# A change to a kernel

A Trainium2 kernel in raw Bass. Each change is traced through the code before it is run; then its result is given, and at the end why.

## The inputs

From the reference program:

~~~python
D_MODEL = 1024
BATCH = 1
SEQ = 512
DEPTH = 1
N_META = 16
BLOCK = 128
LEAD = BLOCK
FOX_HD = 64
FOX_HEADS = D_MODEL // FOX_HD
FOX_W = FOX_HEADS * FOX_HD
RET_HEADS = 4
RET_DK = D_MODEL // (2 * RET_HEADS)
RET_DV = 2 * RET_DK
RET_QK = RET_HEADS * RET_DK
RET_V = RET_HEADS * RET_DV
D_FF = ((8 * D_MODEL // 3 + 127) // 128) * 128
IN_SIZES = (FOX_W, FOX_W, FOX_W, FOX_HEADS, RET_QK, RET_QK, RET_V, RET_V, D_MODEL, D_MODEL)
N_IN = sum(IN_SIZES)
IN_SPLITS = [int(s) for s in np.cumsum(IN_SIZES)[:-1]]
EPS = 1e-6
GN_EPS = 1e-5
ROPE_BASE = 10000.0
FORGET_BIAS_INIT = 3.0
NEG = -1e30
_first_inputs = first_inputs
_narrow_inputs = first_inputs
CHUNK = 64
EPS_2 = 1e-5
N_BRANCH = 2
GMLP_BLOCK = 128
GMLP_WIDTH = 1024
GMLP_GROUPS = 8
GMLP_GDIM = GMLP_WIDTH // GMLP_GROUPS
SSM_INNER = 2 * D_MODEL
SSM_HEAD_DIM = 64
SSM_HEADS = SSM_INNER // SSM_HEAD_DIM
SSM_GROUPS = 4
SSM_HPG = SSM_HEADS // SSM_GROUPS
SSM_STATE = 128
SSM_CONV = 4
SSM_CHUNK = CHUNK
def setup_inputs(seed=0):
    out = dict(first_inputs(seed))
    for name, value in second_inputs(seed + 1).items():
        if name != "x":
            out[name + "_2"] = value
    for name, value in third_inputs(seed + 2).items():
        if name != "x":
            out[name + "_3"] = value
    return out
def setup_inputs(seed=0):
    import zlib
    import numpy as np
    out = dict(_drawn_inputs(seed))
    spreads = {}
    factors = {}
    for name, (base, spread) in spreads.items():
        noise = np.random.default_rng([zlib.crc32(name.encode()), seed]).standard_normal(out[name].shape)
        drawn = base * np.exp(spread * noise) if base else spread * noise
        out[name] = jnp.asarray(drawn.astype(out[name].dtype))
    for name, factor in factors.items():
        out[name] = (out[name] * factor).astype(out[name].dtype)
    return out
~~~

## The kernel

This version passes the check below. Parts that the changes do not touch are left out, as marked.

~~~python
from contextlib import ExitStack
import numpy as np
import concourse.bass as bass
from concourse import mybir
F32 = mybir.dt.float32
ALU = mybir.AluOpType
ACT = mybir.ActivationFunctionType
AX = mybir.AxisListType
P = 128
T = 512
META = 16
TM = T + META
HEAD_ROWS = 32
HALF = TM // 2
NT = T // P
D = 1024
KD = D // P
FF = 2816
KF = FF // P
WEIGHT_SLOTS = 4
# ... lines 21 to 23 left out
def cols(buf, start, width, rows=P, row0=0):
    if isinstance(start, int):
        return buf[row0:row0 + rows, start:start + width]
    return buf[row0:row0 + rows, bass.ds(start, width)]
def steps(eng, n, unroll):
    rounds = n // unroll
# ... lines 30 to 48 left out
    def take(self, total):
        entry = self.free.pop(0)
        signal = Signal(entry[0], entry[1])
        self.free.append([entry[0], entry[1] + total])
        return signal
class Chain:
    def __init__(self, eng, signal, before=0):
        self.eng, self.sem, self.before, self.n = eng, signal, before, 0
# ... lines 57 to 61 left out
class Product:
    def __init__(self, stream, weights, kt, slots, columns, width, ksplit=1):
        self.stream, self.kt, self.slots, self.columns, self.width, self.ksplit = stream, kt, slots, columns, width, ksplit
        self.view = weights.rearrange("(k p) n -> p k n", p=P)
        self.parts = len(columns(0))
        self.first = stream.slots_planned
# ... lines 68 to 77 left out
    def slot(self, u):
        s = self.slot_of(u)
        return self.stream.ring[:, s * SLOT:s * SLOT + self.kt * self.width].rearrange("p (k n) -> p k n", n=self.width)
# ... lines 81 to 92 left out
    def send_rest(self, eng):
        rounds = self.slots // WEIGHT_SLOTS
# ... lines 95 to 103 left out
    def wait_full(self, pe, i, u):
        s = self.slot_of(u)
        pe.wait_ge(self.stream.full[s], CREDIT + self.loads[s] + (i + 1) * 16 * self.parts)
    def done(self, group):
        return self.stream.used, CREDIT + self.first + (group + 1) * self.ksplit
class WeightStream:
    def __init__(self, nc, ctx):
        self.ring = ctx.enter_context(nc.sbuf_tensor("weight_ring", [P, WEIGHT_SLOTS * SLOT], F32))
        self.full = [ctx.enter_context(nc.semaphore(f"weight_slot_full_{s}")) for s in range(WEIGHT_SLOTS)]
        self.used = ctx.enter_context(nc.semaphore("weight_slots_used"))
        self.loads = [0] * WEIGHT_SLOTS
        self.slots_planned = 0
        self.plans = []
        self.at = 0
    def run(self, eng, ahead=True):
# ... lines 119 to 128 left out
class Kernel:
    def __init__(self, nc, ctx):
        self.nc = nc
        self.sems = Semaphores(nc, ctx, 40)
        self.stream = WeightStream(nc, ctx)
        self.ps = ctx.enter_context(nc.psum_tensor("psum", [P, 8 * T], F32))
        self.ctx = ctx
    def bank(self, b, width=T, rows=P, at=0):
        return self.ps[0:rows, b * T + at:b * T + at + width]
    def sb(self, ctx, name, width, rows=P):
        return ctx.enter_context(self.nc.sbuf_tensor(name, [rows, width], F32))
def halves(K, pair, ct, rows=P):
# ... lines 141 to 144 left out
def product_t(K, plan, src, stride, col_tiles, evacuated, meta=False, rows=P, banks=0):
    def program(pe):
        per = WEIGHT_SLOTS // plan.ksplit
        for i, k, u in steps(pe, plan.slots, WEIGHT_SLOTS):
            part, pair = u % plan.ksplit, (u // plan.ksplit) % 2
# ... lines 150 to 166 left out
def product_n(K, plan, src, stride, width, evacuated, meta=False):
    def program(pe):
        for i, k, u in steps(pe, plan.slots, WEIGHT_SLOTS):
            pair = u % 2
# ... lines 171 to 182 left out
            last.then_inc(K.stream.used, 1)
    return program
def rmsnorm_t(K, x, out, stride, gain, eps, meta=False):
# ... lines 186 to 189 left out
    with ExitStack() as ctx:
        r = K.sb(ctx, f"rms_scale_{nc.next_id()}", TM)
        block = ctx.enter_context(nc.Block())
        @block.scalar
        def _(act):
            for j in range(KD):
                c = slice(j * stride, j * stride + width)
                act.activation(out[:, c], x[:, c], ACT.Square).then_inc(squared.h, 1)
            act.wait_ge(*shifted(1))
            act.activation(r[:, 0:width], r[:, 0:width], ACT.Sqrt).then_inc(rooted.h, 1)
# ... lines 200 to 209 left out
        def _(dve):
            dve.wait_ge(*summed(1))
            dve.tensor_scalar(r[:, 0:width], K.ps[:, 0:width], 1.0 / D, eps, ALU.mult, ALU.add).then_inc(shifted.h, 1)
# ... lines 213 to 219 left out
def swiglu(K, u, stride, x, up, down, meta=False):
# ... lines 221 to 224 left out
    with ExitStack() as ctx:
        hidden = K.sb(ctx, f"ffn_hidden_{nc.next_id()}", KF * width)
        gated = K.sb(ctx, f"ffn_gate_{nc.next_id()}", 2 * width)
        block = ctx.enter_context(nc.Block())
        @block.sync
        def _(sync):
            K.stream.run(sync)
            K.stream.run(sync)
        @block.tensor
        def _(pe):
            product_t(K, up, u, stride, 2, [products], meta)(pe)
            pe.wait_ge(*products(up.groups))
            product_t(K, down, hidden, width, 1, [added], meta)(pe)
        @block.scalar
        def _(act):
            for i, k, s in steps(act, up.groups, WEIGHT_SLOTS):
                pair = s % 2
                act.wait_ge(*up.done(k))
                act.wait_ge(*products(k - 1))
                gate = gated[:, pair * width:(pair + 1) * width]
                if meta:
                    act.activation(split(gate), halves(K, pair, 0), ACT.Silu).then_inc(silus.h, 1)
                else:
                    act.activation(gate, K.bank(2 * pair), ACT.Silu).then_inc(silus.h, 1)
        @block.vector
        def _(dve):
            for i, k, s in steps(dve, up.groups, WEIGHT_SLOTS):
                pair = s % 2
# ... lines 253 to 259 left out
            for i, k, s in steps(dve, down.groups, WEIGHT_SLOTS):
                pair = s % 2
                dve.wait_ge(*down.done(k))
# ... lines 263 to 267 left out
def head_norm_t(K, tiles, tables, eps):
# ... lines 269 to 275 left out
    with ExitStack() as ctx:
# ... lines 277 to 280 left out
        block = ctx.enter_context(nc.Block())
# ... lines 282 to 284 left out
        def _(sync):
            sync.dma_start(gather[:, :], tables["head_gather"]).then_inc(landed.h, 16)
            sync.dma_start(scatter[:, :], tables["head_scatter"]).then_inc(landed.h, 16)
        @block.scalar
        def _(act):
            for k in range(0, n, 2):
                if k >= PLACES:
                    act.wait_ge(*summed(k - PLACES + 1))
                act.activation(square_of(k), tiles[k][0], ACT.Square).then_inc(squared[0].h, 1)
            act.wait_ge(*shifted(1))
            act.activation(r[:, 0:full], r[:, 0:full], ACT.Sqrt).then_inc(rooted.h, 1)
# ... lines 296 to 319 left out
        def _(dve):
            for k in range(1, n, 2):
                if k >= PLACES:
                    dve.wait_ge(*summed(k - PLACES + 1))
                dve.tensor_tensor(square_of(k), tiles[k][0], tiles[k][0], ALU.mult).then_inc(squared[1].h, 1)
            dve.wait_ge(*summed(n))
            dve.tensor_scalar(r[:, 0:full], K.ps[0:HEAD_ROWS, 0:full], 1.0 / 64, eps, ALU.mult, ALU.add).then_inc(shifted.h, 1)
# ... lines 327 to 336 left out
def load_vectors(K, rows):
    nc = K.nc
    total = sum(n for _, _, n in rows)
    tiles = -(-total // P)
    K.vectors = K.sb(K.ctx, "vector_columns", tiles * P)
    K.column = {}
    pieces, at = [], 0
    for name, src, n in rows:
        K.column[name] = at
        done = 0
# ... lines 347 to 354 left out
        block = ctx.enter_context(nc.Block())
        @block.sync
        def _(sync):
            sync.wait_ge(*cleared(1))
            for t, r, src, n in pieces:
                sync.dma_start(rows_sb[r:r + n, t * P:(t + 1) * P], src).then_inc(landed.h, 16)
        @block.tensor
        def _(pe):
            pe.wait_ge(*landed(16 * len(pieces)))
            for t in range(tiles):
                last = pe.transpose(K.bank(t // 4, P, P, (t % 4) * P), rows_sb[:, t * P:(t + 1) * P], K.ident[:, :])
            last.then_inc(turned.h, 1)
        @block.vector
        def _(dve):
            dve.memset(rows_sb[:, :], 0.0).then_inc(cleared.h, 1)
            dve.wait_ge(*turned(1))
            dve.tensor_copy(K.vectors[:, :], K.ps[:, 0:tiles * P])
def vector(K, name):
    return lambda j=0: cols(K.vectors, K.column[name] + j, 1)
def load_x(K, x, meta, buf, stride):
    nc = K.nc
    landed, turned, copied = K.sems.take(32), K.sems.take(KD), K.sems.take(KD)
    with ExitStack() as ctx:
        rows = K.sb(ctx, "x_rows", NT * D)
        meta_rows = K.sb(ctx, "meta_rows", D, META)
        block = ctx.enter_context(nc.Block())
        @block.sync
        def _(sync):
            sync.dma_start(rows[:, :].rearrange("p (t d) -> p t d", d=D), x.rearrange("(t p) d -> p t d", p=P))\
                .then_inc(landed.h, 16)
            sync.dma_start(meta_rows[:, :], meta).then_inc(landed.h, 16)
        @block.tensor
        def _(pe):
            pe.wait_ge(*landed(32))
            for j in range(KD):
                pe.wait_ge(*copied(j - 1))
                b = 2 * (j % 2)
                for t in range(NT):
                    pe.transpose(K.bank(b, P, P, t * P), rows[:, t * D + j * P:t * D + (j + 1) * P], K.ident[:, :])
                pe.transpose(K.bank(b + 1, META), meta_rows[:, j * P:(j + 1) * P], K.ident[0:META, 0:META])\
                    .then_inc(turned.h, 1)
        @block.vector
        def _(dve):
            for j in range(KD):
# ... lines 399 to 405 stand in the diff
        block = ctx.enter_context(nc.Block())
        @block.tensor
        def _(pe):
            for j in range(tiles):
# ... lines 410 to 416 stand in the diff
            for j in range(tiles):
                dve.wait_ge(*turned(j + 1))
                dve.tensor_copy(dst[:, j * T:(j + 1) * T], K.bank(j % 2)).then_inc(copied.h, 1)
def project_t(K, plan, src, stride, dst, dst_stride, meta=False, func=None, bias=None, rows=P, col_tiles=2,
              ring_follows=True):
    nc = K.nc
    read = K.sems.take(plan.groups)
    with ExitStack() as ctx:
        block = ctx.enter_context(nc.Block())
        @block.sync
        def _(sync):
            K.stream.run(sync, ring_follows)
        @block.tensor
        def _(pe):
            product_t(K, plan, src, stride, col_tiles, [read], meta, rows)(pe)
        @block.scalar
        def _(act):
            for i, k, u in steps(act, plan.groups, WEIGHT_SLOTS):
                pair = u % 2
                act.wait_ge(*plan.done(k))
# ... lines 437 to 445 left out
def project_n(K, plan, src, stride, dst, width, total, meta_dst=None, func=None):
    nc = K.nc
    read = K.sems.take(plan.groups)
    with ExitStack() as ctx:
        block = ctx.enter_context(nc.Block())
        @block.sync
        def _(sync):
            K.stream.run(sync)
        @block.tensor
        def _(pe):
            product_n(K, plan, src, stride, width, [read], meta_dst is not None)(pe)
        @block.scalar
        def _(act):
            for i, k, u in steps(act, plan.groups, WEIGHT_SLOTS):
                pair = u % 2
                act.wait_ge(*plan.done(k))
# ... lines 462 to 464 left out
                if meta_dst is not None:
                    last = act.activation(cols(meta_dst, k * width, width, META), K.bank(4 + pair, width, META), ACT.Copy)
                last.then_inc(read.h, 1)
def add_product(K, plan, src, stride, x, x_stride):
    nc = K.nc
    added = K.sems.take(plan.groups)
    with ExitStack() as ctx:
        block = ctx.enter_context(nc.Block())
        @block.sync
        def _(sync):
            K.stream.run(sync)
        @block.tensor
        def _(pe):
            product_t(K, plan, src, stride, 2, [added])(pe)
        @block.vector
        def _(dve):
            for i, k, u in steps(dve, plan.groups, WEIGHT_SLOTS):
                dve.wait_ge(*plan.done(k))
                for ct in range(2):
# ... lines 484 to 491 stand in the diff
        @block.sync
        def _(sync):
            K.stream.run(sync)
            K.stream.run(sync)
        @block.tensor
        def _(pe):
# ... lines 498 to 513 stand in the diff
                last.then_inc(weighed.h, 1)
                dve.wait_ge(*weighed(k + 1))
                dve.wait_ge(*first(plan_a.groups))
                for ct in range(2):
                    a, b = cols(gate_a, (k * 2 + ct) * T, T), cols(gate_b, (k * 2 + ct) * T, T)
                    last = dve.tensor_tensor(a, a, b, ALU.add)
                last.then_inc(summed.h, 1)
# ... lines 521 to 524 left out
def forget_sums(K, plan, u, bias, ncB):
# ... lines 526 to 529 left out
    H = FOX_HEADS
    with ExitStack() as ctx:
# ... lines 532 to 534 left out
        block = ctx.enter_context(nc.Block())
        @block.sync
        def _(sync):
            sync.dma_start(b[:, :], bias.rearrange("(h a) -> h a", a=1)).then_inc(bias_landed.h, 16)
            K.stream.run(sync)
# ... lines 540 to 550 left out
        def _(dve):
            chain = Chain(dve, own)
            dve.wait_ge(*plan.done(0))
# ... lines 554 to 556 left out
            chain(dve.tensor_scalar(z[:, 0:META], K.bank(1, META, H, HALF - META), b[:, 0:1], -1.0, ALU.add, ALU.mult))
# ... lines 558 to 563 left out
            for h in range(H):
                dve.wait_ge(*spread(h - 1))
                dve.tensor_scalar(row[:, (h % 2) * TM:(h % 2 + 1) * TM], sums[:, :], K.ident[0:H, h:h + 1], None, ALU.mult)\
                   .then_inc(picked.h, 1)
        @block.scalar
        def _(act):
            act.wait_ge(*own(4))
            act.activation(a[:, :], a[:, :], ACT.Exp).then_inc(act_own.h, 1)
            act.wait_ge(*act_own(1))
            act.activation(a[:, :], a[:, :], ACT.Ln, bias=1.0).then_inc(act_own.h, 1)
            for h in range(H):
# ... lines 575 to 593 stand in the diff
        stat = [K.sb(ctx, f"fox_stat_{a}", 4) for a in range(4)]
# ... lines 595 to 639 stand in the diff
                            .then_inc(weighed.h, 1)
        @block.vector
        def _(dve):
            with dve.Fori(0, rounds) as r:
                for s in range(n + 3):
                    if s < n:
                        a, h, i = S[s]
                        b, Ls, st = s % 2, L[s % 3], stat[s % 4]
                        w = META + (i + 1) * P
                        head = (r * ROUND + a) * 2 + h
                        chain = Chain(dve, score_steps, (r * n + s) * 3)
                        dve.wait_ge(*scored(r * n + s + 1))
                        dve.wait_ge(*turned(r * n + s - 2))
                        chain(dve.scalar_tensor_tensor(out=Ls[:, 0:w], in0=K.ps[:, score_at(b):score_at(b) + w],
                                                       scalar=64 ** -0.5, in1=cols(ncB, head * TM, w), op0=ALU.mult, op1=ALU.add))
                        diag = Ls[:, w - P:w]
                        chain(dve.tensor_tensor(diag, diag, K.causal[:, :], ALU.add))
                        chain(dve.tensor_reduce(st[:, 0:1], Ls[:, 0:w], AX.X, ALU.max, negate=True))
                    if s >= 3:
                        a, h, i = S[s - 3]
                        b, st = (s - 3) % 2, stat[(s - 3) % 4]
# ... lines 661 to 684 stand in the diff
def retention(K, q, k, v, v_meta, rg, y, tables):
    nc = K.nc
    H = RET_HEADS
    swapped, rotated, turned, scaled = K.sems.take(H), K.sems.take(H), K.sems.take(H), K.sems.take(H)
    scored, decayed, states, stated, out, normed, turned_y = (K.sems.take(H) for _ in range(7))
    own_n = 20
    own, rooted, gated = K.sems.take(H * own_n), K.sems.take(H), K.sems.take(H)
    loaded = K.sems.take(16 * 7)
    with ExitStack() as ctx:
# ... lines 694 to 698 left out
        qs, qx, t1 = K.sb(ctx, "ret_q", T), K.sb(ctx, "ret_q_xi", T), K.sb(ctx, "ret_tmp", TM)
        ks, kz = K.sb(ctx, "ret_k", TM), K.sb(ctx, "ret_k_zeta", T)
        kz_meta = K.sb(ctx, "ret_k_zeta_meta", P, META)
# ... lines 702 to 705 left out
        block = ctx.enter_context(nc.Block())
        @block.sync
        def _(sync):
            for dst, name in ((cos, "rope_cos"), (sin, "rope_sin"), (swap, "swap"), (decay, "decay"), (xi, "xi")):
                sync.dma_start(dst[:, :], tables[name]).then_inc(loaded.h, 16)
            sync.dma_start(zeta[:, 0:2 * H], tables["zeta"]).then_inc(loaded.h, 16)
            sync.dma_start(zeta[0:META, 2 * H:3 * H], tables["zeta_meta"]).then_inc(loaded.h, 16)
        @block.tensor
        def _(pe):
            pe.wait_ge(*loaded(16 * 7))
            with pe.Fori(0, H) as h:
# ... lines 717 to 724 left out
                pe.transpose(K.bank(2, P, META, P), ks[:, T:TM], K.ident[:, :]).then_inc(turned.h, 1)
# ... lines 726 to 728 left out
                last.then_inc(scored.h, 1)
# ... lines 730 to 758 left out
        def _(dve):
            dve.wait_ge(*loaded(16 * 7))
            with dve.Fori(0, H) as h:
# ... lines 762 to 774 left out
                dve.wait_ge(*scored(h + 1))
# ... lines 776 to 811 left out
def project_conv_t(K, plan, src, stride, dst, taps, name_w, name_b, tiles):
# ... lines 813 to 815 left out
    with ExitStack() as ctx:
# ... lines 817 to 819 left out
        def _(sync):
            K.stream.run(sync)
        @block_.tensor
        def _(pe):
            product_t(K, plan, src, stride, 2, [lambda k: convolved(k * per)])(pe)
        @block_.vector
        def _(dve):
            for i, k, u in steps(dve, plan.groups, WEIGHT_SLOTS):
                dve.wait_ge(*plan.done(k))
# ... lines 829 to 836 left out
        def _(act):
            for i, k, u in steps(act, plan.groups, WEIGHT_SLOTS):
                act.wait_ge(*convolved((k + 1) * per))
                for ct in range(2):
                    a = (u % 2) * 2 + ct
                    last = act.activation(cols(dst, (2 * k + ct) * T, T), acc[:, a * T:(a + 1) * T], ACT.Silu)
                last.then_inc(read.h, 1)
def conv_swiglu(K, u, stride, x, up, down, name_w, name_b, gate_first):
# ... lines 845 to 848 left out
    with ExitStack() as ctx:
# ... lines 850 to 853 left out
        def _(sync):
            K.stream.run(sync)
            K.stream.run(sync)
        @block_.tensor
        def _(pe):
            product_t(K, up, u, stride, 2, [lambda k: convolved(k * per)])(pe)
            pe.wait_ge(*products(up.groups))
            product_t(K, down, hidden, T, 1, [added])(pe)
        @block_.vector
        def _(dve):
            def multiply(k, pair):
                dve.wait_ge(*silus(k + 1))
                dve.tensor_tensor(cols(hidden, k * T, T), acc[:, pair * 2 * T:(pair * 2 + 1) * T],
                                  acc[:, (pair * 2 + 1) * T:(pair * 2 + 2) * T], ALU.mult).then_inc(products.h, 1)
            for i, k, s in steps(dve, up.groups, WEIGHT_SLOTS):
                pair = s % 2
                dve.wait_ge(*up.done(k))
# ... lines 871 to 878 left out
            for i, k, s in steps(dve, down.groups, WEIGHT_SLOTS):
                dve.wait_ge(*down.done(k))
# ... lines 881 to 883 left out
        def _(act):
            for i, k, s in steps(act, up.groups, WEIGHT_SLOTS):
                a = (s % 2) * 2
                act.wait_ge(*convolved((k + 1) * per))
                act.activation(acc[:, a * T:(a + 1) * T], acc[:, a * T:(a + 1) * T], ACT.Silu).then_inc(silus.h, 1)
def weigh(K, plan, src, gate, total=None):
    nc = K.nc
    weighed = K.sems.take(plan.groups)
    with ExitStack() as ctx:
        block_ = ctx.enter_context(nc.Block())
        @block_.sync
        def _(sync):
            K.stream.run(sync)
        @block_.tensor
        def _(pe):
            product_t(K, plan, src, T, 2, [weighed])(pe)
        @block_.vector
        def _(dve):
            for i, k, u in steps(dve, plan.groups, WEIGHT_SLOTS):
                dve.wait_ge(*plan.done(k))
# ... lines 904 to 913 left out
def spatial_gate(K, v, gu, ws, ln_w, ln_b, bs):
    nc = K.nc
    G = GMLP_GROUPS
# ... lines 917 to 919 left out
    with ExitStack() as ctx:
        w_rows, w_t = K.sb(ctx, "gmlp_w", G * P), K.sb(ctx, "gmlp_w_t", G * P)
        gain, bias, token_bias = (K.sb(ctx, f"gmlp_{n}", G * P) for n in ("gain", "bias", "token_bias"))
# ... lines 923 to 926 left out
        def _(sync):
            sync.dma_start(w_rows[:, :].rearrange("t (g s) -> t g s", s=P), ws.rearrange("g t s -> t g s")).then_inc(loaded.h, 16)
            for dst, src in ((gain, ln_w), (bias, ln_b), (token_bias, bs)):
                sync.dma_start(dst[:, :], src.rearrange("g n -> (g n)").partition_broadcast(P)).then_inc(loaded.h, 16)
# ... lines 931 to 944 left out
        def _(act):
            with act.Fori(0, G) as g:
                act.wait_ge(*own(g * own_n + 9))
                act.activation(rstd[:, :], rstd[:, :], ACT.Sqrt).then_inc(rooted.h, 1)
# ... lines 949 to 981 left out
def ssm_times(K, plan, u, dt_bias, a_log, acum, acum_n, dt_n, end_n, chunk_starts):
    nc = K.nc
    H = SSM_HEADS
# ... lines 985 to 991 left out
        def _(sync):
            sync.dma_start(small[:, 0:1], dt_bias.rearrange("(h a) -> h a", a=1)).then_inc(loaded.h, 16)
            sync.dma_start(small[:, 1:2], a_log.rearrange("(h a) -> h a", a=1)).then_inc(loaded.h, 16)
            sync.dma_start(starts[:, :], chunk_starts[0:H, :]).then_inc(loaded.h, 16)
            K.stream.run(sync)
# ... lines 997 to 1037 left out
def ssm_groups(K, bt, ct, bn, cbm, mask):
    nc = K.nc
    G = SSM_GROUPS
# ... lines 1041 to 1045 left out
        def _(sync):
            sync.dma_start(m[:, :], mask).then_inc(loaded.h, 16)
# ... lines 1048 to 1058 left out
        def _(act):
            for g in range(G):
                act.wait_ge(*turned(g + 1))
                act.activation(bn[:, g * T:(g + 1) * T], K.bank(g % 2), ACT.Copy).then_inc(copied.h, 1)
        @block_.vector
        def _(dve):
            dve.wait_ge(*loaded(16))
            for g in range(G):
                dve.wait_ge(*turned(g + 1))
                dve.tensor_tensor(cbm[:, g * T:(g + 1) * T].rearrange("p (c n) -> p c n", n=P),
                                  K.bank(2 + g % 2).rearrange("p (c n) -> p c n", n=P),
                                  m[:, :].unsqueeze(1).to_broadcast([P, NT, P]), ALU.mult).then_inc(masked.h, 1)
def ssm_scan(K, xs, z, bn, cbm, ct, acum, acum_n, dt_n, end_n, d_skip):
    nc = K.nc
    H, NP = SSM_HEADS, SSM_PAIRS
    (picked, staged, b_staged, spread, turned, exps, floored, decays, carried, aged, states, stated, weighted, out, summed, done) = \
        (K.sems.take(NP) for _ in range(16))
# ... lines 1076 to 1094 left out
        def _(sync):
            sync.dma_start(d_heads[:, :], d_skip.partition_broadcast(P)).then_inc(loaded.h, 16)
# ... lines 1097 to 1239 left out
        def _(sync):
            K.stream.ahead(sync)
# ... lines 1242 to 1271 left out
def second_block(K, d, tables, X, U, plans):
    V = lambda name: vector(K, name)
    H = SSM_HEADS
# ... lines 1275 to 1298 left out
        gate_b = K.sb(mix, "gate_b2", KD * T)
# ... lines 1300 to 1311 left out
        def _(sync):
            K.stream.run(sync)
        @block_.tensor
        def _(pe):
            product_t(K, plan, src, T, 2, [weighed])(pe)
# ... lines 1317 to 1324 left out
NSA_HEADS = 8
NSA_GROUPS = 2
CMP_BLOCK = 32
# ... lines 1328 to 1330 left out
BIAS_W = 3 * P + T
HEAD = 64
def distance_bias(K, rel_bias, onehot, flip, scratch, table):
    nc = K.nc
    H, L = NSA_HEADS, 2 * T
    N = H * BIAS_W // T
# ... lines 1337 to 1372 left out
def compress(K, kv, kc, vc, pos, w1, w2, b2, eps, gain):
    nc = K.nc
    G = NSA_GROUPS
# ... lines 1376 to 1378 left out
        K.sems.take(n) for n in (1, 1, 2, 2, 2, 1, 1, 1, 1, 1))
# ... lines 1380 to 1383 left out
        rows, post = K.sb(ctx, "cmp_pos_rows", 2 * P, CMP_BLOCK), K.sb(ctx, "cmp_pos", 2 * CMP_BLOCK)
# ... lines 1385 to 1461 left out
def nsa_attention(K, q, k, v, kc, vc, gates, bias, y):
    nc = K.nc
    PAIRS = NSA_HEADS // 2
    S = [(h, i, br) for h in range(2) for i in range(NT) for br in range(3)]
    n = len(S)
    q_staged, k_staged = K.sems.take(PAIRS), K.sems.take(PAIRS)
    scored, probs, turned, turned_copied, weighed = (K.sems.take(PAIRS * n) for _ in range(5))
    score_steps, out_steps = K.sems.take(PAIRS * n * 2), K.sems.take(PAIRS * n * 3)
    with ExitStack() as ctx:
        qs = K.sb(ctx, "nsa_q_pair", T)
        ks = [K.sb(ctx, "nsa_k_selected", T), K.sb(ctx, "nsa_k_window", T)]
        kcs, vcs = K.sb(ctx, "nsa_k_group_cmp", CMP), K.sb(ctx, "nsa_v_group_cmp", HEAD, CMP)
        L = [K.sb(ctx, f"nsa_scores_{a}", T) for a in range(3)]
        pt = [K.sb(ctx, f"nsa_probs_t_{a}", T) for a in range(2)]
# ... lines 1476 to 1533 left out
        def _(dve):
            with dve.Fori(0, PAIRS) as j:
                for s in range(n + 3):
# ... lines 1537 to 1551 left out
                    if s >= 3:
# ... lines 1553 to 1563 left out
                        else:
                            dst = acc[:, :] if br == 1 else cols(y, i * T + (j * 2 + h) * HEAD, HEAD)
                            chain(dve.scalar_tensor_tensor(out=dst, in0=o, scalar=scale, in1=acc[:, :], op0=ALU.mult, op1=ALU.add))
        @block_.scalar
        def _(act):
            with act.Fori(0, PAIRS) as j:
                act.wait_ge(*scored(j * n))
                act.activation(qs[:, :], cols(q, j * T, T), ACT.Copy).then_inc(q_staged.h, 1)
                for s in range(n + 2):
# ... lines 1573 to 1581 left out
                    if s < n:
                        Ls, w, st = L[s % 3], width(s), stat[s % 4]
# ... lines 1584 to 1588 left out
def rwkv_features(K, d, starts64, rw, A, R, B, C, ends, gate, bonus):
    nc = K.nc
    N = RWKV_TILES
# ... lines 1592 to 1594 left out
    V = lambda name: vector(K, name)
# ... lines 1596 to 1604 left out
        def _(sync):
            sync.dma_start(w2a2[0:64, :], d["w2_3"][0]).then_inc(loaded.h, 16)
            sync.dma_start(w2a2[64:P, :], d["a2_3"][0]).then_inc(loaded.h, 16)
            sync.dma_start(g2[:, :], d["g2_3"][0]).then_inc(loaded.h, 16)
            sync.dma_start(starts[:, :], starts64).then_inc(loaded.h, 16)
# ... lines 1610 to 1674 left out
def rwkv_scan(K, A, R, B, C, v, ends, masks, y):
    nc = K.nc
    N = RWKV_TILES
# ... lines 1678 to 1683 left out
    staged, staged_ar, done = K.sems.take(N), K.sems.take(N), K.sems.take(N)
# ... lines 1685 to 1688 left out
    with ExitStack() as ctx:
# ... lines 1690 to 1702 left out
        def spread(tiles, i, n=1, over=2 * NT):
# ... lines 1704 to 1709 left out
        def _(sync):
            sync.dma_start(m[:, :], masks).then_inc(loaded.h, 16)
        @block_.gpsimd
        def _(pool):
            with pool.Fori(0, N) as j:
                pool.wait_ge(*mm((j - 1) * PE_N + 7))
                pool.tensor_copy(b[:, :], cols(B, j * T, T))
                pool.tensor_copy(c_[:, :], cols(C, j * T, T))
                pool.tensor_copy(vs[:, :], cols(v, j * T, T)).then_inc(staged.h, 1)
        @block_.tensor
        def _(pe):
# ... lines 1721 to 1729 left out
            with pe.Fori(0, N) as j:
# ... lines 1731 to 1778 left out
                for n in range(CHUNKS):
                    c, o = n // 2, CHUNK * (n % 2)
                    S = states[n % 2]
# ... lines 1782 to 1811 left out
        def _(act):
            with act.Fori(0, N) as j:
                def copy(n, dst, src):
                    act.wait_ge(*mm(j * PE_N + n))
                    act.activation(dst, src, ACT.Copy).then_inc(acted.h, 1)
                act.wait_ge(*done(j))
# ... lines 1818 to 1824 left out
                act.activation(vn[:, :], K.bank(4), ACT.Copy).then_inc(acted.h, 1)
# ... lines 1826 to 1831 left out
        def _(dve):
            dve.wait_ge(*loaded(16))
            with dve.Fori(0, N) as j:
# ... lines 1835 to 1897 left out
                for n in range(CHUNKS):
                    o = CHUNK * (n % 2)
                    tok = slice(o, o + CHUNK)
                    S, S_next = states[n % 2], states[(n + 1) % 2]
# ... lines 1902 to 1915 left out
                dve.tensor_copy(cols(y, j * T, T), K.bank(2)).then_inc(done.h, 1)
def rwkv_output(K, y, bonus, gate, dst):
    nc = K.nc
    N = RWKV_TILES
    summed, own, acts = K.sems.take(2 * N), K.sems.take(8 * N), K.sems.take(2 * N)
    V = lambda name: vector(K, name)
# ... lines 1922 to 1933 left out
        def _(act):
            for t in range(N):
                act.wait_ge(*own(t * 8 + 1))
                act.activation(sq[:, :], y[:, t * T:(t + 1) * T], ACT.Square).then_inc(acts.h, 1)
                act.wait_ge(*own(t * 8 + 2))
                act.activation(r[:, :], r[:, :], ACT.Sqrt).then_inc(acts.h, 1)
# ... lines 1940 to 1955 left out
def third_block(K, d, tables, X, U, plans, scratch):
    V = lambda name: vector(K, name)
    rmsnorm_t(K, X, U, TM, V("norm1_g_3"), 1e-6)
    with ExitStack() as mix:
        mixed = K.sb(mix, "mixer_out", KD * T)
        with ExitStack() as nsa:
# ... lines 1962 to 1964 left out
            gates = K.sb(nsa, "nsa_gates", NT * 3 * NSA_HEADS)
# ... lines 1966 to 1974 left out
            bias = K.sb(nsa, "nsa_bias", NSA_HEADS * BIAS_W)
# ... lines 1976 to 2001 left out
        def _(sync):
            sync.dma_start(mask[:, :], seen).then_inc(loaded.h, 16)
        @block_.vector
        def _(dve):
            dve.wait_ge(*loaded(16))
            g = gates[:, 0:3 * NSA_HEADS:3]
            dve.tensor_scalar(g, g, mask[:, 0:1], None, ALU.mult)
def project_shift_t(K, plan, src, stride, dst):
    nc = K.nc
    taps, tiles = 2, 14
# ... lines 2012 to 2014 left out
    with ExitStack() as ctx:
        block_ = ctx.enter_context(nc.Block())
        @block_.sync
        def _(sync):
            K.stream.run(sync)
        @block_.tensor
        def _(pe):
            product_t(K, plan, src, stride, 2, [lambda k: shifted(k * per)])(pe)
        @block_.vector
        def _(dve):
# ... lines 2025 to 2028 left out
            for i, k, u in steps(dve, plan.groups, WEIGHT_SLOTS):
                dve.wait_ge(*plan.done(k))
                chain = Chain(dve, shifted, k * per)
                for ct in range(2):
                    t = 2 * k + ct
                    w = [vector(K, "rwkv_mix")(tiles + t), vector(K, "rwkv_mix")(t)]
                    dst_t = cols(dst, t * T, T)
                    bank = K.bank((u % 2) * 2 + ct)
                    chain(dve.tensor_scalar(dst_t, bank, w[0], None, ALU.mult))
                    dst_s = cols(dst, t * T + 1, T - 1)
# ... lines 2039 to 2041 left out
def twice(ap):
    return ap.rearrange("(a n) -> a n", a=1)
def first_block(K, d, tables, X, U, plans):
    nc = K.nc
    V = lambda name: vector(K, name)
    rmsnorm_t(K, X, U, TM, V("norm_ffn1"), 1e-6, meta=True)
# ... lines 2048 to 2060 stand in the diff
                project_n(K, plans["fox_v"], U, TM, v, 256, D, v_meta)
# ... lines 2062 to 2069 stand in the diff
            v, v_meta = K.sb(ret, "ret_v", NT * D), K.sb(ret, "ret_v_meta", D, META)
            project_t(K, plans["ret_q"], U, TM, q, T)
            project_t(K, plans["ret_k"], U, TM, k, TM, meta=True)
# ... lines 2073 to 2081 stand in the diff
def block(start, step=256, width=256):
    return lambda k: [(0, width, k * step + start)]
def pair(second):
    return lambda k: [(0, P, k * P), (P, P, k * P + second)]
def plan_weights(K, d):
    S, plans = K.stream, {}
    def add(name, weights, kt, slots, columns, width=256, ksplit=1):
        plans[name] = Product(S, weights, kt, slots, columns, width, ksplit)
    w = d["w_in"][0]
    add("ffn1_up", d["w_ffn1_in"][0], KD, KF, pair(FF))
    add("ffn1_down", d["w_ffn1_out"][0], KF // 2, 2 * KD, block(0, P, P), P, 2)
    add("fox_q", w, KD, 4, block(0))
# ... lines 2094 to 2104 stand in the diff
    add("ffn2_up", d["w_ffn2_in"][0], KD, KF, pair(FF))
    add("ffn2_down", d["w_ffn2_out"][0], KF // 2, 2 * KD, block(0, P, P), P, 2)
    w = d["w_in_2"][0]
    add("gate_a2", w, KD, 4, block(0))
    add("gmlp_u", w, KD, 4, block(2048))
    add("gmlp_v", w, KD, 4, block(3072))
    add("w_proj_a", d["w_proj_a_2"][0], KD, 4, block(0))
# ... lines 2112 to 2117 left out
    add("ffn_up2", d["ffn_w_up_2"][0], KD, KF, pair(FF))
# ... lines 2119 to 2129 left out
def write_t(K, buf, stride, out):
    nc = K.nc
    turned, copied, written = K.sems.take(KD), K.sems.take(KD), K.sems.take(16 * NT)
    with ExitStack() as ctx:
        rows = K.sb(ctx, f"out_rows_{nc.next_id()}", NT * D)
# ... lines 2135 to 2145 left out
        def _(dve):
            for n in range(2 * NT):
                dve.wait_ge(*turned(n + 1))
                dve.tensor_copy(rows[:, n * T:(n + 1) * T], K.bank(n % 2)).then_inc(copied.h, 1)
        @blk.sync
        def _(sync):
            for t in range(NT):
                sync.wait_ge(*copied(2 * t + 2))
                sync.dma_start(out[t * P:(t + 1) * P, :], rows[:, t * D:(t + 1) * D]).then_inc(written.h, 16)
            sync.wait_ge(*written(16 * NT))
def setup(K, tables):
    nc = K.nc
    K.ident = K.sb(K.ctx, "identity", P)
    K.ones = K.sb(K.ctx, "ones", P)
    K.head_ones = K.sb(K.ctx, "head_ones", P)
    K.causal = K.sb(K.ctx, "causal_mask", P)
    with ExitStack() as ctx:
        block_ = ctx.enter_context(nc.Block())
        @block_.vector
        def _(dve):
            dve.memset(K.ones[:, :], 1.0)
        @block_.gpsimd
        def _(pool):
            for h in K.sems.all + K.stream.full + [K.stream.used]:
                pool.sem_inc(h, CREDIT)
    landed = K.sems.take(16 * 3)
    with ExitStack() as ctx:
        block_ = ctx.enter_context(nc.Block())
        @block_.sync
        def _(sync):
            for dst, name in ((K.ident, "ident"), (K.head_ones, "head_ones"), (K.causal, "causal")):
                sync.dma_start(dst[:, :], tables[name]).then_inc(landed.h, 16)
            sync.wait_ge(*landed(16 * 3))
def three_blocks_kernel(nc, d, tables, scratch, out):
    with ExitStack() as ctx:
        K = Kernel(nc, ctx)
        setup(K, tables)
        plans = plan_weights(K, d)
        vec = []
        def add(name, ap, n, doubled=False):
            vec.append((name, ap, n))
# ... lines 2187 to 2211 left out
        U = K.sb(ctx, "normalized", KD * TM)
# ... lines 2213 to 2271 left out
~~~

## The check

Each version is built for the chip and then run in the instruction-level simulator with its race detector on. The run must end, and the outputs must be finite and agree with the reference within bounds. A version can fail by a data race, a semaphore race, a deadlock, NaN or inf, wrong values, a read of memory that it has not written, or a refusal by the build. The simulator fills memory that was never written with NaN and refuses most reads of bytes that still belong to an earlier tile.

## Change 1, to the kernel above

~~~diff
--- before.py
+++ after.py
@@ -399,7 +399,8 @@
                 dve.wait_ge(*turned(j + 1))
                 dve.tensor_copy(buf[:, j * stride:j * stride + TM], K.ps[:, 2 * (j % 2) * T:2 * (j % 2) * T + TM])\
                    .then_inc(copied.h, 1)
-def turn_tokens(K, src, dst, tiles):
+def turn_tokens(K, src, dst, tiles, place=None):
+    place = place or (lambda t, j: (t * tiles + j) * P)
     nc = K.nc
     turned, copied = K.sems.take(tiles), K.sems.take(tiles)
     with ExitStack() as ctx:
@@ -410,7 +411,7 @@
                 pe.wait_ge(*copied(j - 1))
                 for t in range(NT):
                     last = pe.transpose(K.bank(j % 2, P, P, t * P),
-                                        src[:, t * tiles * P + j * P:t * tiles * P + (j + 1) * P], K.ident[:, :])
+                                        src[:, place(t, j):place(t, j) + P], K.ident[:, :])
                 last.then_inc(turned.h, 1)
         @block.vector
         def _(dve):
@@ -484,8 +485,10 @@
                     x_t = cols(x, (k * 2 + ct) * x_stride, T)
                     last = dve.tensor_tensor(x_t, x_t, K.bank(2 * (u % 2) + ct), ALU.add)
                 last.then_inc(added.h, 1)
-def gated_sum(K, plan_a, src_a, plan_b, src_b, gate_a, gate_b):
-    nc = K.nc
+def gated_sum(K, plan_a, src_a, plan_b, src_b, gates, bias):
+    nc = K.nc
+    gate_a, gate_b = gates[:, 0:KD * T], gates[:, KD * T:2 * KD * T]
+    opened = K.sems.take(2 * KD)
     first, weighed, summed = K.sems.take(plan_a.groups), K.sems.take(plan_b.groups), K.sems.take(plan_b.groups)
     with ExitStack() as ctx:
         block = ctx.enter_context(nc.Block())
@@ -498,16 +501,23 @@
             product_t(K, plan_a, src_a, T, 2, [first])(pe)
             pe.wait_ge(*first(plan_a.groups))
             product_t(K, plan_b, src_b, T, 2, [weighed])(pe)
+        @block.scalar
+        def _(act):
+            for t in range(2 * KD):
+                g = gates[:, t * T:(t + 1) * T]
+                act.activation(g, g, ACT.Sigmoid, bias=bias(t)).then_inc(opened.h, 1)
         @block.vector
         def _(dve):
             for i, k, u in steps(dve, plan_a.groups, WEIGHT_SLOTS):
                 dve.wait_ge(*plan_a.done(k))
+                dve.wait_ge(*opened(2 * k + 2))
                 for ct in range(2):
                     g = cols(gate_a, (k * 2 + ct) * T, T)
                     last = dve.tensor_tensor(g, g, K.bank(2 * (u % 2) + ct), ALU.mult)
                 last.then_inc(first.h, 1)
             for i, k, u in steps(dve, plan_b.groups, WEIGHT_SLOTS):
                 dve.wait_ge(*plan_b.done(k))
+                dve.wait_ge(*opened(KD + 2 * k + 2))
                 for ct in range(2):
                     g = cols(gate_b, (k * 2 + ct) * T, T)
                     last = dve.tensor_tensor(g, g, K.bank(2 * (u % 2) + ct), ALU.mult)
@@ -575,19 +585,23 @@
                 act.wait_ge(*spread(h + 1))
                 b0 = 2 * (h % 2) * T
                 act.activation(ncB[:, h * TM:(h + 1) * TM], K.ps[:, b0:b0 + TM], ACT.Copy).then_inc(copied.h, 1)
-def fox_attention(K, q, k, v, v_meta, ncB, y):
+def fox_attention(K, q, k, v, v_meta, ncB, side, side_src, side_dst):
     nc = K.nc
     PAIRS = FOX_HEADS // 2
-    ROUND = 2
+    ROUND, QK_PLACES = 4, 2
     rounds = PAIRS // ROUND
     S = [(a, h, i) for a in range(ROUND) for h in range(2) for i in range(NT)]
     n = len(S)
+    PAIR_STEPS, SIDE_STEPS = n // ROUND, n // WEIGHT_SLOTS
+    HALF_SLOT = SIDE_STEPS // 2
+    assert side.slots == rounds * WEIGHT_SLOTS and 2 * HALF_SLOT * 2 == 2 * KD
+    side_first, side_read = K.sems.take(side.slots), K.sems.take(2 * side.slots)
     q_staged, k_staged = K.sems.take(PAIRS), K.sems.take(PAIRS)
     scored, probs, turned, turned_copied, weighed, out = (K.sems.take(rounds * n) for _ in range(6))
     score_steps, recips = K.sems.take(rounds * n * 3), K.sems.take(rounds * n)
     with ExitStack() as ctx:
-        qs = [K.sb(ctx, f"fox_q_{a}", T) for a in range(ROUND)]
-        ks = [K.sb(ctx, f"fox_k_{a}", TM) for a in range(ROUND)]
+        qs = [K.sb(ctx, f"fox_q_{a}", T) for a in range(QK_PLACES)]
+        ks = [K.sb(ctx, f"fox_k_{a}", TM) for a in range(QK_PLACES)]
         L = [K.sb(ctx, f"fox_scores_{a}", TM) for a in range(3)]
         pt = [K.sb(ctx, f"fox_probs_t_{a}", T) for a in range(2)]
         pt_meta = [K.sb(ctx, f"fox_probs_t_meta_{a}", P, META) for a in range(2)]
@@ -595,45 +609,63 @@
         block = ctx.enter_context(nc.Block())
         def score_at(b):
             return (2 * b + 1) * T - META
+        @block.sync
+        def _(sync):
+            K.stream.run(sync)
         @block.gpsimd
         def _(pool):
             with pool.Fori(0, rounds) as r:
                 for a in range(ROUND):
-                    pool.wait_ge(*scored(r * n - (ROUND - 1 - a) * (n // ROUND)))
-                    pool.tensor_copy(ks[a][:, :], cols(k, (r * ROUND + a) * TM, TM)).then_inc(k_staged.h, 1)
+                    pair = r * ROUND + a
+                    pool.wait_ge(*scored((pair - 1) * PAIR_STEPS))
+                    pool.tensor_copy(ks[a % QK_PLACES][:, :], cols(k, pair * TM, TM)).then_inc(k_staged.h, 1)
         @block.tensor
         def _(pe):
+            def side_step(r, s):
+                f, part = s // SIDE_STEPS, s % SIDE_STEPS
+                ct, first = part // HALF_SLOT, part % HALF_SLOT * 2
+                if part == 0:
+                    side.wait_full(pe, r, f)
+                if first == 0:
+                    pe.wait_ge(*side_read(r * 2 * WEIGHT_SLOTS + s // HALF_SLOT))
+                for kt in (first, first + 1):
+                    last = pe.matmul(K.bank(7), side.slot(f)[:, kt, ct * P:(ct + 1) * P], side_src[:, kt * TM:kt * TM + T],
+                                     start=kt == 0, stop=kt == KD - 1)
+                if first + 2 == KD:
+                    last.then_inc(*((K.stream.used, 1) if ct else (side_first.h, 1)))
             with pe.Fori(0, rounds) as r:
                 for s in range(n + 3):
                     if s < n:
                         a, h, i = S[s]
                         b = s % 2
+                        q_a, k_a = qs[a % QK_PLACES], ks[a % QK_PLACES]
                         if h == 0 and i == 0:
                             pe.wait_ge(*q_staged(r * ROUND + a + 1))
                             pe.wait_ge(*k_staged(r * ROUND + a + 1))
                         pe.wait_ge(*score_steps((r * n + s - 2) * 3 + 1))
                         rows = slice(64 * h, 64 * h + 64)
-                        lhs = qs[a][rows, i * P:(i + 1) * P]
-                        pe.matmul(K.ps[:, score_at(b):score_at(b) + META], lhs, ks[a][rows, T:TM], start=True, stop=True)
-                        pe.matmul(K.bank(2 * b + 1, (i + 1) * P), lhs, ks[a][rows, 0:(i + 1) * P], start=True, stop=True)\
+                        lhs = q_a[rows, i * P:(i + 1) * P]
+                        pe.matmul(K.ps[:, score_at(b):score_at(b) + META], lhs, k_a[rows, T:TM], start=True, stop=True)
+                        pe.matmul(K.bank(2 * b + 1, (i + 1) * P), lhs, k_a[rows, 0:(i + 1) * P], start=True, stop=True)\
                             .then_inc(scored.h, 1)
+                        side_step(r, s)
                     if 2 <= s < n + 2:
                         done = s - 2
                         _, _, i = S[done]
-                        b, Ls = done % 2, L[done % 3]
+                        Ls = L[done % 3]
                         pe.wait_ge(*probs(r * n + done + 1))
-                        pe.wait_ge(*turned_copied(r * n + done - 1))
-                        pe.wait_ge(*out(r * n + done - 1))
-                        pe.transpose(K.bank(6 + b, P, META), Ls[:, 0:META], K.ident[:, :])
+                        pe.wait_ge(*turned_copied(r * n + done))
+                        pe.transpose(K.bank(5, P, META), Ls[:, 0:META], K.ident[:, :])
                         for t in range(i + 1):
-                            last = pe.transpose(K.bank(4 + b, P, P, t * P), Ls[:, META + t * P:META + (t + 1) * P], K.ident[:, :])
+                            last = pe.transpose(K.bank(4, P, P, t * P), Ls[:, META + t * P:META + (t + 1) * P], K.ident[:, :])
                         last.then_inc(turned.h, 1)
                     if s >= 3:
                         a, h, i = S[s - 3]
                         b = (s - 3) % 2
                         head = ((r * ROUND + a) * 2 + h) * 64
                         pe.wait_ge(*turned_copied(r * n + s - 2))
-                        o = K.bank(6 + b, 64, P, 128)
+                        pe.wait_ge(*out(r * n + s - 3))
+                        o = K.bank(6, 64)
                         for t in range(i + 1):
                             pe.matmul(o, pt[b][:, t * P:(t + 1) * P], cols(v, head + t * D, 64), start=t == 0, stop=False)
                         pe.matmul(o, pt_meta[b][:, :], cols(v_meta, head, 64, META), start=False, stop=True)\
@@ -661,24 +693,36 @@
                         dve.wait_ge(*weighed(r * n + s - 2))
                         dve.reciprocal(st[:, 2:3], st[:, 1:2]).then_inc(recips.h, 1)
                         dve.wait_ge(*recips(r * n + s - 2))
-                        dve.tensor_scalar(cols(y, ((r * ROUND + a) * 2 + h) * 64 + i * D, 64), K.bank(6 + b, 64, P, 128),
+                        dve.tensor_scalar(cols(q, (r * ROUND + a) * T + (i * P + h * 64), 64), K.bank(6, 64),
                                           st[:, 2:3], None, ALU.mult).then_inc(out.h, 1)
         @block.scalar
         def _(act):
             with act.Fori(0, rounds) as r:
-                for a in range(ROUND):
-                    act.wait_ge(*scored(r * n - (ROUND - 1 - a) * (n // ROUND)))
-                    act.activation(qs[a][:, :], cols(q, (r * ROUND + a) * T, T), ACT.Copy).then_inc(q_staged.h, 1)
+                def stage_q(a):
+                    pair = r * ROUND + a
+                    act.wait_ge(*scored((pair - 1) * PAIR_STEPS))
+                    act.activation(qs[a % QK_PLACES][:, :], cols(q, pair * T, T), ACT.Copy).then_inc(q_staged.h, 1)
+                def read_side(e):
+                    f, ct = e // 2, e % 2
+                    if ct:
+                        act.wait_ge(*side.done(r * WEIGHT_SLOTS + f))
+                    else:
+                        act.wait_ge(*side_first(r * WEIGHT_SLOTS + f + 1))
+                    act.activation(cols(side_dst, (r * 2 * WEIGHT_SLOTS + e) * T, T), K.bank(7), ACT.Copy).then_inc(side_read.h, 1)
+                stage_q(0)
                 for s in range(n + 2):
                     if s >= 2:
                         _, _, i = S[s - 2]
                         b = (s - 2) % 2
                         act.wait_ge(*turned(r * n + s - 1))
                         act.wait_ge(*weighed(r * n + s - 3))
-                        act.activation(pt_meta[b][:, :], K.bank(6 + b, P, META), ACT.Copy)
-                        act.activation(pt[b][:, 0:(i + 1) * P], K.bank(4 + b, (i + 1) * P), ACT.Copy).then_inc(turned_copied.h, 1)
+                        act.activation(pt_meta[b][:, :], K.bank(5, P, META), ACT.Copy)
+                        act.activation(pt[b][:, 0:(i + 1) * P], K.bank(4, (i + 1) * P), ACT.Copy).then_inc(turned_copied.h, 1)
+                    if s >= HALF_SLOT and s % HALF_SLOT == 0:
+                        read_side(s // HALF_SLOT - 1)
                     if s < n:
-                        _, _, i = S[s]
+                        if s % PAIR_STEPS == 2 and s // PAIR_STEPS + 1 < ROUND:
+                            stage_q(s // PAIR_STEPS + 1)
                         Ls, w, st = L[s % 3], META + (S[s][2] + 1) * P, stat[s % 4]
                         act.wait_ge(*score_steps((r * n + s) * 3 + 3))
                         act.activation(Ls[:, 0:w], Ls[:, 0:w], ACT.Exp, bias=st[:, 0:1], accum_out=st[:, 1:2]).then_inc(probs.h, 1)
@@ -2048,13 +2092,13 @@
     swiglu(K, U, TM, X, plans["ffn1_up"], plans["ffn1_down"], meta=True)
     rmsnorm_t(K, X, U, TM, V("norm_mix"), 1e-6, meta=True)
     with ExitStack() as mix:
-        ya = K.sb(mix, "fox_y_t", KD * T)
+        q = ya = K.sb(mix, "fox_q_then_y_t", KD * T)
+        gates = K.sb(mix, "mix_gates", 2 * KD * T)
         with ExitStack() as fox:
             v = K.sb(fox, "fox_v", NT * D)
             v_meta = K.sb(fox, "fox_v_meta", D, META)
-            y = K.sb(fox, "fox_y", NT * D)
             with ExitStack() as qk:
-                q, k = K.sb(qk, "fox_q", KD * T), K.sb(qk, "fox_k", KD * TM)
+                k = K.sb(qk, "fox_k", KD * TM)
                 ncB = K.sb(qk, "fox_forget", FOX_HEADS * TM)
                 project_t(K, plans["fox_q"], U, TM, q, T)
                 project_t(K, plans["fox_k"], U, TM, k, TM, meta=True)
@@ -2062,8 +2106,8 @@
                 forget_sums(K, plans["fox_f"], U, d["b_forget"][0], ncB)
                 head_norm_t(K, [(q[:, t * T:(t + 1) * T], V("fox_q_norm")(0), False) for t in range(KD)]
                             + [(k[:, t * TM:(t + 1) * TM], V("fox_k_norm")(0), True) for t in range(KD)], tables, 1e-6)
-                fox_attention(K, q, k, v, v_meta, ncB, y)
-            turn_tokens(K, y, ya, KD)
+                fox_attention(K, q, k, v, v_meta, ncB, plans["gates1"], U, gates)
+            turn_tokens(K, q, ya, KD, lambda t, j: j * T + t * P)
         yb = K.sb(mix, "ret_y_t", KD * T)
         with ExitStack() as ret:
             q, k = K.sb(ret, "ret_q_t", RET_HEADS * T), K.sb(ret, "ret_k_t", RET_HEADS * TM)
@@ -2073,9 +2117,7 @@
             project_n(K, plans["ret_v"], U, TM, v, 256, D, v_meta)
             project_t(K, plans["ret_g"], U, TM, yb, T, func=ACT.Silu)
             retention(K, q, k, v, v_meta, yb, yb, tables)
-        gates = K.sb(mix, "mix_gates", 2 * KD * T)
-        project_t(K, plans["gates1"], U, TM, gates, T, func=ACT.Sigmoid, bias=V("b_gate"))
-        gated_sum(K, plans["w_o_fox"], ya, plans["w_o_ret"], yb, gates[:, 0:KD * T], gates[:, KD * T:2 * KD * T])
+        gated_sum(K, plans["w_o_fox"], ya, plans["w_o_ret"], yb, gates, V("b_gate"))
         add_product(K, plans["w_out1"], gates, T, X, TM)
     rmsnorm_t(K, X, U, TM, V("norm_ffn2"), 1e-6)
     swiglu(K, U, TM, X, plans["ffn2_up"], plans["ffn2_down"])
@@ -2094,11 +2136,11 @@
     add("fox_k", w, KD, 4, block(1024))
     add("fox_v", w, KD, 4, block(2048))
     add("fox_f", w, KD, 1, block(3072, 0, FOX_HEADS), FOX_HEADS)
+    add("gates1", w, KD, 8, block(6160))
     add("ret_q", w, KD, 2, block(3088))
     add("ret_k", w, KD, 2, block(3600))
     add("ret_v", w, KD, 4, block(4112))
     add("ret_g", w, KD, 4, block(5136))
-    add("gates1", w, KD, 8, block(6160))
     add("w_o_fox", d["w_o_fox"][0], KD, 4, block(0))
     add("w_o_ret", d["w_o_ret"][0], KD, 4, block(0))
     add("w_out1", d["w_out"][0], KD, 4, block(0))
~~~

### Trace

1. Diff, hunk by hunk.
 - `turn_tokens`: the source column comes from `place(t, j)`.
 - `gated_sum`: takes `gates` and `bias`; new ScalarE program sigmoids 16 tiles in place, semaphore `opened`; two new DVE waits.
 - `fox_attention` head: `ROUND` 4, `QK_PLACES` 2, side product `gates1`, semaphores `side_first`, `side_read`; `qs`/`ks` stay two each.
 - Sync program runs the weight stream; Pool stages `ks[a % 2]`.
 - PE: `side_step` into bank 7, called after the scores; transposes now use single banks 4 and 5; output uses bank 6.
 - DVE: output goes into `q`. ACT: `stage_q`, `read_side`, copies from banks 4, 5 and 7.
 - `first_block`: `q` and `ya` share one buffer, `gates` is allocated early, `y` is gone, the sigmoid projection is gone.
 - `plan_weights`: `gates1` moves after `fox_f`.

2. `turn_tokens` in place. For j, PE reads `j*T + t*P` for t = 0..3, the 512 columns of tile j, and DVE writes `dst[:, j*T:(j+1)*T]` after `turned(j + 1)`. Does a later j read overwritten columns? Tile j+1 is disjoint. Attention writes at `pair*T + i*P + h*64`, so block (j, t) holds tokens of tile t and the 128 channels of pair j. Its transpose is the right block of `ya`.

3. `gated_sum`. DVE for group k uses tiles 2k and 2k+1 and waits `opened(2 * k + 2)`; for gate_b, tiles 8+2k and 9+2k, `opened(KD + 2 * k + 2)`. The last value is 8+6+2 = 16, equal to `take(2 * KD)`. Bias runs over columns 0..15 of `b_gate`, a [P,1] operand. ScalarE touches no PSUM here. Its waits cover both products.

4. Constants in attention. PAIRS = 8, rounds = 2, n = 4*2*4 = 32, PAIR_STEPS = 8, SIDE_STEPS = 8, HALF_SLOT = 4. The assert gives 8 == 2*4 and 16 == 16. `side_first` gets one increment per slot, 8. ACT's `read_side` fires at s = 4, 8, ..., 32, e = 0..7, giving 16 over two rounds. Totals match the takes.

5. Weight order. Runs now go fox_q, fox_k, fox_v, fox_f, gates1, ret_q, which is the plan order. `wait_full(pe, r, f)` uses trip r and slot f, as two rounds of four require. Lines 68 to 77 and 119 to 128 are left out, so the sending side is not traced.

6. Space. In the fox phase `y` and `ya` (16384 + 16384 bytes) are replaced by `gates` (32768), with `q` unchanged in size. The sum is the same. In the retention phase `gates` adds 32768. The visible buffers there, beside `K.vectors`, are X and U 33792, ring 32768 if SLOT is 2048, constants 2048, ya 16384, gates 32768, yb 16384, q 8192, k 8448, v 16384 and v_meta 4096, 171264 in all, plus about 11 KiB printed in `retention`. Lines 694 to 698 and 702 to 705 are left out, so the total cannot be formed.

7. Staging of q and k. ACT stages pair 0 before the loop and pairs 1, 2, 3 at s = 2, 10, 18. For pair 2 it waits `scored(8)`, so pair 0's last read of `qs[0]` is complete. PE waits `q_staged` = 3 at s = 16. ACT has reached s = 10 by then. In round 1, pair 4 waits `scored(24)`, which covers pair 2, the previous user of place 0. DVE writes pair a's part of `q` only after its scores, which came after its staging copy. No hazard in this part.

8. Single banks. PE transposes item `done` after `turned_copied(r * n + done)`, meaning items 0..done-1 are copied out of banks 4 and 5. At s = 4, done = 2: two copies are needed, and ACT makes the second at its s = 3. Bank 6: PE at s waits `out(r * n + s - 3)`, so earlier outputs are evacuated. Bank 7: PE waits `side_read` before each start. Banks 1, 3 and the META tails of banks 0, 2 stay with scores.

9. Does the bank 7 handshake fit the order of each queue? First the PE order, inside one iteration s < n: scores, then `side_step(r, s)`, then under `if 2 <= s < n + 2` the transposes of item s-2 with `last.then_inc(turned.h, 1)`.
 PE, r = 0:
 - s = 0: part 0, ct 0, first 0; `side_read(0)` is already met.
 - s = 1: first 2, no wait.
 - s = 2: first 4; then transposes item 0, turned = 1.
 - s = 3: first 6, `first + 2 == KD`, ct 0, so `side_first` = 1; then item 1 is transposed, turned = 2.
 - s = 4: scores; part 4, ct = 4 // 4 = 1, first = 0, so `pe.wait_ge(*side_read(r * 2 * WEIGHT_SLOTS + s // HALF_SLOT))` is `side_read(1)`. Item 2's transposes stand behind this wait.

10. Now ACT, r = 0:
 - s = 2: `turned(1)`, copies item 0, then exp of item 2.
 - s = 3: `turned(2)`, copies item 1, then exp of item 3.
 - s = 4: first `act.wait_ge(*turned(r * n + s - 1))`, which is `turned(3)`. Only after the two copies comes `if s >= HALF_SLOT and s % HALF_SLOT == 0: read_side(0)`, the first increment of `side_read`.

11. Can anything else raise either semaphore? `turned` in this function is incremented only by PE, once per item, and reaches 3 with item 2 at PE s = 4. `side_read` is incremented only in `read_side`. Could the credit make `side_read(1)` pass early? The Signal class is left out, but the same call form serves as a strict wait elsewhere, for example `turned(j + 1)` for the j-th transpose. `setup` adds the same CREDIT to each semaphore, which lets indices at or below zero pass. A credit that let index 1 pass would break those too, and the earlier `copied(j - 1)` waits with them.

12. Can PE issue past the wait? Its instruction stream is one program. The only reordering the Trainium skill gives for TensorE is an LDWEIGHTS pulled ahead of matmuls; matmuls start and complete in program order. A transpose is a matmul there. Item 2's transpose therefore does not run. PE waits for ACT's `read_side(0)`, ACT waits for `turned(3)`, and `turned(3)` lies behind PE's wait. The cycle is closed on every schedule.

13. Remaining waits. ACT's `weighed(r * n + s - 3)` at s = 4 is `weighed(1)`, from PE s = 3, met. DVE's score for item 4 still proceeds, then DVE stops as PE does. Nothing breaks the cycle.

14. Weighing. The arithmetic of banks, staging, in-place turning and gate waits holds where printed. The retention space total is the one open build question and cannot be decided from these lines. The fault found is certain at r = 0, s = 4 of `fox_attention`: PE holds on `side_read(1)` and ACT on `turned(3)`. The forecast is a deadlock there, before any output is written.

Verdict before the run: it deadlocks (chance of passing: 3 in 100).

### Result

The version deadlocked.

~~~text
DeadlockException: Deadlock detected!
simulate(): machine quiescent with 14 timeline(s) still parked — deadlock:
  Core 0: PE waits for ACT, ACT waits for SP, SP waits for PE.
  The program has branches, so an instruction said to be still to come may never run.
  Core 0: PE is stuck at I-2185 (Matmult, kernel.py:632): stage_signal_39 (Sem139) is 64 and must be >= 65. ACT I-4361 (Activation, kernel.py:711) would add 1, but comes 5 instructions after I-4344, where ACT is stuck; 83 more instructions would add to it.
  Core 0: ACT is stuck at I-4344 (RegisterAlu, just before kernel.py:719): stage_signal_4 (Sem104) is 98 and must be >= 99. SP I-14019 (DMACopy, kernel.py:1650) would add 16, but comes 410 instructions after I-1991, where SP is stuck; 48 more instructions would add to it.
  Core 0: SP is stuck at I-1991 (DMACopy, kernel.py:87): weight_slots_used (Sem144) is 115 and must be >= 116. PE I-2284 (Matmult, kernel.py:632) would add 1, but comes 51 instructions after I-2185, where PE is stuck; 112 more instructions would add to it.
  Core 0: DVE is stuck at I-3308 (Reciprocal, kernel.py:694): stage_signal_6 (Sem106) is 73 and must be >= 74. PE I-2172 (Matmult, kernel.py:671) adds 1 on each pass of its loop, and PE is stuck in that loop at I-2185; 49 more i
~~~

## Trying a fix

Steps 9 to 12 found it: PE's `side_read(1)` reads 64 of 65, ACT's `turned(3)` 98 of 99. SP, at 115 of 116, waits on PE; ACT's missing increment is PE's. `read_side` needs nothing from that step's transposes, so it must precede `turned`.

~~~diff
--- before.py
+++ after.py
@@ -712,4 +712,6 @@
                 stage_q(0)
                 for s in range(n + 2):
+                    if s >= HALF_SLOT and s % HALF_SLOT == 0:
+                        read_side(s // HALF_SLOT - 1)
                     if s >= 2:
                         _, _, i = S[s - 2]
@@ -719,6 +721,4 @@
                         act.activation(pt_meta[b][:, :], K.bank(5, P, META), ACT.Copy)
                         act.activation(pt[b][:, 0:(i + 1) * P], K.bank(4, (i + 1) * P), ACT.Copy).then_inc(turned_copied.h, 1)
-                    if s >= HALF_SLOT and s % HALF_SLOT == 0:
-                        read_side(s // HALF_SLOT - 1)
                     if s < n:
                         if s % PAIR_STEPS == 2 and s // PAIR_STEPS + 1 < ROUND:
~~~

At ACT s = 4, `read_side(0)` now waits only for `side_first(1)`, raised at PE s = 3. That raises `side_read` to 1, so PE transposes item 2 and `turned(3)` follows. The same holds at s = 8 to 32, where every wait reaches back to PE s - 1. Counts and space are unchanged. Left-out lines and later phases, which the deadlock kept from running, such as the early `gates1` order and the in-place turning, are the remaining risk. Chance of passing: 88 in 100.

The patched version passed the check.

The run confirms the repair in the build and the simulator (no chip ran it). The patch cures the cycle and keeps every wait, with the side product still in the loop: `side_first` and `side.done` are raised at PE s - 1, ahead of the `turned(s - 1)` that ACT awaits next. The forecast's "every wait reaches back to PE s - 1" is true of `read_side`'s waits, but not of every wait; `turned(r * n + s - 1)` needs PE's transposes of step s itself. Its "must precede `turned`" is too strong: by the printed lines, `side_step` placed after the transposes in PE's program would open the cycle too (not run). Nor was the `gates1` order wholly kept from running, since PE stood in its first slot.

## Why change 1 failed

The deciding rule comes from the code: when the increment that each of two waits needs stands, in program order, behind the other wait, neither wait ends. The Trainium skill's TensorE page lets only LDWEIGHTS move ahead, while matmuls keep program order. Before the change `gates1` was a `project_t` of its own, so no handshake over a side product stood in the attention loop. A chip would hang too (not run).

The trace in hindsight. Steps 9, 10 and 12 decided it, and DVE's stop at its Reciprocal, needing 74 against 73, fits `weighed(2)` and step 13. Step 11 had to reason without the left-out Signal class; the wait that was left one short settles that the credit did not let index 1 pass. Steps 5 and 6 left the sending side and the retention space open. The patched version leaves both unchanged, so its pass settles them for the build and the simulator. Step 14's "before any output is written" holds of the kernel's `out` only: at s = 3 `weighed(1)` had let DVE write item 0's block into `q`.

To carry over. When two engines wait on each other in a loop, write out both programs, starting with the first trip where a buffer is reused, and check that each handshake's increment stands before that engine's wait on anything the other issues after its own wait for that increment.
